# A change to a kernel

A Trainium2 kernel in raw Bass. Each change is traced through the code before it is run; then its result is given, and at the end why.

## The inputs

From the reference program:

~~~python
D_MODEL = 1024
BATCH = 1
SEQ = 512
DEPTH = 2
N_MIXERS = 2
SSM_GROUP = 16
SSM_GROUPS = D_MODEL // SSM_GROUP
SSM_STATE = 64
DT_MIN = 1e-3
DT_MAX = 1e-1
SSM_C_STD = 0.5
SB_HEADS = 16
SB_HEAD_DIM = D_MODEL // SB_HEADS
Q_BLOCK = 128
FFN_HIDDEN = -(-8 * D_MODEL // (3 * 256)) * 256
DEEPNORM_ALPHA = (2 * DEPTH) ** 0.25
DEEPNORM_BETA = (8 * DEPTH) ** -0.25
LN_EPS = 1e-5
N_SSM_LAYERS = (DEPTH + 1) // 2
N_SB_LAYERS = DEPTH // 2
A_GROUPS = 8
A_GROUP_DIM = 64
A_WIDTH = A_GROUPS * A_GROUP_DIM
A_CHUNK = 128
B_HEADS = 8
B_HEAD_DIM = 64
B_WIDTH = B_HEADS * B_HEAD_DIM
B_BRANCHES = ((128, 1), (512, 4), (2048, 16))
B_BLOCK = 128
C_HEADS = 4
C_DK = 128
C_DV = 256
C_GATE_RANK = 16
C_TAU = 16.0
C_CHUNK = 64
D_FF = 2816
CONV_W = 3
EPS = 1e-6
NEG = -1e30
N_EVEN = (DEPTH + 1) // 2
N_ODD = DEPTH // 2
EVEN_IN = 2 * A_WIDTH + 3 * B_WIDTH
ODD_IN = 2 * C_HEADS * C_DK + 2 * C_HEADS * C_DV + C_GATE_RANK
_drawn_inputs = setup_inputs
def setup_inputs(seed=0):
    out = dict(first_inputs(seed))
    for name, value in second_inputs(seed + 1).items():
        if name != "x":
            out[name + "_2"] = value
    return out
def setup_inputs(seed=0):
    import zlib
    import numpy as np
    out = dict(_drawn_inputs(seed))
    spreads = {}
    factors = {'ssm_a_re': 8.0,
     'ev_a_ln_g_2': 3.069,
     'ev_a_ln_b_2': 8.0,
     'ev_q_g_2': 8.0,
     'ev_k_g_2': 8.0,
     'ffn_conv_b_2': 6.837}
    for name, (base, spread) in spreads.items():
        noise = np.random.default_rng([zlib.crc32(name.encode()), seed]).standard_normal(out[name].shape)
        drawn = base * np.exp(spread * noise) if base else spread * noise
        out[name] = __import__('jax').numpy.asarray(drawn.astype(out[name].dtype))
    for name, factor in factors.items():
        out[name] = (out[name] * factor).astype(out[name].dtype)
    return out
~~~

## The kernel

This version passes the check below. Parts that the changes do not touch are left out, as marked.

~~~python
import math
from contextlib import ExitStack
import concourse.bass as bass
from concourse import mybir
ALU = mybir.AluOpType
ACT = mybir.ActivationFunctionType
AX = mybir.AxisListType
F32 = mybir.dt.float32
F32R = mybir.dt.float32r
I32 = mybir.dt.int32
P = 128
SEQ = 512
D = 1024
DC = D // P
TT = SEQ // P
# ... lines 16 to 50 left out
def plan_stages():
# ... lines 52 to 59 left out
    stages, it, part, evac, pair = {}, 0, 0, 4, DC
    for row in rows:
        s = Stage(*row)
        s.it0, s.part0, s.evac0, s.pair0 = it, part, evac, pair
# ... lines 64 to 70 left out
def build_blocks(nc, t, out):
    ST = plan_stages()
    run = list(ST)
    with ExitStack() as ctx:
# ... lines 75 to 79 left out
        def at(name, shape, offset, dtype=F32):
            return nc.alloc_sbuf_tensor_at(name, shape, dtype, offset=offset)
# ... lines 82 to 89 left out
        def sem(name):
            return ctx.enter_context(nc.semaphore(name))
        psum = ctx.enter_context(nc.psum_tensor("psum", [P, 8, 512], F32))
        bank = [psum[:, i, :] for i in range(8)]
# ... lines 94 to 98 left out
        xhi, xhi_at = new("x_hi", [P, DC, SEQ], F32R)
        xlo, _ = new("x_lo", [P, DC, SEQ], F32R)
        res, res_at = new("residual", [P, DC, SEQ])
        hhi, hid_at = new("hidden_hi", [P, FC, SEQ], F32R)
# ... lines 103 to 107 left out
        ident, _ = new("ident", [P, P])
# ... lines 109 to 146 left out
        x_f = at("x_feat", [P, DC, SEQ], xhi_at)
        states = at("states", [P, NCH, 4, 2, 8], xhi_at + 16 * KB)
        c_st = at("c_stage", [P, 2, 8, GP], xhi_at)
        x_perm = at("x_by_group", [P, 32, TAU, GH], xhi_at + 16 * KB)
# ... lines 151 to 180 left out
        v_t = at("v_tok", [P, TT, D], res_at)
# ... lines 182 to 186 left out
        after, _ = new("mask_after", [P, P])
# ... lines 188 to 207 left out
        stat = at("even_stats", [P, 128], tmp_at + 15 * KB + 512)
        gv_stats, gv_mv = stat[:, 0:24].rearrange("p (n k) -> p n k", n=TT), stat[:, 24:32].rearrange("p (n k) -> p n k", n=TT)
        gv_rs = stat[:, 32:36]
        neg_max = stat[:, 40:48].rearrange("p (b n) -> p b n", b=2)
        den = stat[:, 48:56].rearrange("p (b n) -> p b n", b=2)
        rden = stat[:, 56:64].rearrange("p (b n) -> p b n", b=2)
# ... lines 214 to 219 left out
        gvt = at("gla_v_tok", [P, TT, D], hid_at + 16 * KB)
# ... lines 221 to 231 left out
        wga = at("gate_w", [P, DC, P], tmp_at)
        wga_hi = at("gate_w_hi", [P, DC, P], tmp_at + 4 * KB, F32R)
        wga_lo = at("gate_w_lo", [P, DC, P], tmp_at + 8 * KB, F32R)
        gst = at("gla_states", [P, 2, GLA_CHUNKS, GLA_DV], tmp_at)
        sq_odd = at("gla_squares", [P, 2, SEQ], hid_at + 56 * KB)
        o_rs = at("gla_rstd", [P, 2, SEQ], hid_at + 60 * KB)
# ... lines 238 to 244 stand in the diff
        act_out, zhi_done = sem("act_out"), sem("zhi_done")
        hid_ready = sem("hid_ready")
        ld_a, ld_b, ld_c, ld_x, ld_d, ld_prm = (sem(f"ld_{n}") for n in "a b c x d prm".split())
        consts, dve_link, act_link = sem("consts"), sem("dve_link"), sem("act_link")
        a_rows, tr_a, tr_b, tr_c, tr_prm = (sem(n) for n in "a_rows tr_a tr_b tr_c tr_prm".split())
        c_copied, tr_u, u_copied = (sem(n) for n in "c_copied tr_u u_copied".split())
        skip_ready, toe_early, toe_late, toe_pool = (sem(n) for n in "skip_ready toe_early toe_late toe_pool".split())
        trig_in, trig_out = sem("trig_in"), sem("trig_out")
        bb_ready, lam_ready, v_ready, tr_v, vt_copied = (
            sem(n) for n in "bb_ready lam_ready v_ready tr_v vt_copied".split())
        w_ready, pool_link, k_done, k_copied, toe_zero = (
            sem(n) for n in "w_ready pool_link k_done k_copied toe_zero".split())
        s_in, s_copied, tr_x, xhi_done, scan_done = (
            sem(n) for n in "s_in s_copied tr_x xhi_done scan_done".split())
        y_done, y_copied, tr_y, gelu_done = (sem(n) for n in "y_done y_copied tr_y gelu_done".split())
        x_ready, x_permuted = sem("x_ready"), sem("x_permuted")
        ln_sums, ln_xc, ln_sq, ln_sq_used, ln_n, ln_a, ln_hi = (
            sem(n) for n in "ln_sums ln_xc ln_sq ln_sq_used ln_n ln_a ln_hi".split())
        shift_done, ln_shifted, dev_sq, ln_m2, ln_var = (
            sem(n) for n in "shift_done ln_shifted dev_sq ln_m2 ln_var".split())
        neg_ready, z_done, abs_done, exp_done, ln_part, sp_done, sums_done = (
            sem(n) for n in "neg_ready z_done abs_done exp_done ln_part sp_done sums_done".split())
        cs_done, w_done, o_done, o_hi, o_ready = (sem(n) for n in "cs_done w_done o_done o_hi o_ready".split())
        ld_even, tab_done, ws_tr, ws_copied, ws_ready, s4_ready, tables = (
            sem(n) for n in "ld_even tab_done ws_tr ws_copied ws_ready s4_ready tables".split())
        ev_link, gv_link, qk_sq, qk_ms, qk_ln, qk_rstd, gv_var, gv_rstd, gv_scaled, gv_gained, vn_ready = (
            sem(n) for n in "ev_link gv_link qk_sq qk_ms qk_ln qk_rstd gv_var gv_rstd gv_scaled gv_gained vn_ready".split())
        gm_done, gm_copied, gm_hi, gm_ready = (sem(n) for n in "gm_done gm_copied gm_hi gm_ready".split())
        qn_ready, vb_staged, sc_done, sm_done, mx_done, pexp, den_done, pn_done, tr_p, pt_copied, pv_done, b_hi, b_ready, step_link = (
            sem(n) for n in ("qn_ready vb_staged sc_done sm_done mx_done pexp den_done pn_done tr_p pt_copied pv_done "
                             "b_hi b_ready step_link").split())
        ld_odd, wga_zero, wga_hi_s, wga_ready, ga_done, ga_copied, la_done, la_lin, la_link, ln_a1, cum_done = (
            sem(n) for n in ("ld_odd wga_zero wga_hi_s wga_ready ga_done ga_copied la_done la_lin la_link ln_a1 cum_done").split())
        ek_done, gq_done, en_done, gkt_done, last_done, es_done, gks_done, tr_k, kt_copied, at_done, at_ready = (
            sem(n) for n in ("ek_done gq_done en_done gkt_done last_done es_done gks_done tr_k kt_copied at_done at_ready").split())
        kv_done, st_ready, st_link, go_done, go_copied, go_sq, go_ms, go_link, go_hi, go_ready = (
            sem(n) for n in ("kv_done st_ready st_link go_done go_copied go_sq go_ms go_link go_hi go_ready").split())
        conv_a, conv_b, rms_t, tr_out, out_rows = (
# ... lines 283 to 289 stand in the diff
            def link(ins):
                count[0] += 1
                ins.then_inc(s, 1)
                eng.wait_ge(s, count[0])
            return link
        norm_stage = {0: "ssm_out", 1: "down0", 2: "w_o", 3: "down1", 5: "ev_out", 6: "cdown0", 7: "od_out"}
        def chunk_done(n, c):
            return ST[norm_stage[n]].evac0 + c + 1
# ... lines 298 to 303 left out
        def tile_source(name, i, half, first=0):
            if name == "glu":
                return wcols(t["ssm_w_glu"][0], i * 256 + (first * 256 + (1 - half) * D))
# ... lines 307 to 313 left out
            if name in ("down0", "down1", "cdown0", "cdown1"):
# ... lines 315 to 317 left out
            w, col = {
                "q": ("sb_w_qkv", 0), "k": ("sb_w_qkv", D), "v": ("sb_w_qkv", 2 * D),
# ... lines 320 to 328 left out
        TOE_EARLY = {"sp": (0, 5), "act": (5, TAU)}
        TOE_LATE = {"sp": (0, 4), "pool": (4, TAU)}
# ... lines 331 to 335 left out
        def _(sp):
            sp.dma_start(a_st[:, 0, :], t["ssm_a_re"][0].rearrange("(j g) p -> j (g p)", g=2)).then_inc(ld_a, 16)
            sp.dma_start(a_st[:, 1, :], t["ssm_a_im"][0].rearrange("(j g) p -> j (g p)", g=2)).then_inc(ld_a, 16)
            sp.dma_start(dt_st[:, :], t["ssm_log_dt"][0].rearrange("(j g) -> j g", g=2)).then_inc(ld_a, 16)
            for ri, name in enumerate(("ssm_b_re", "ssm_b_im")):
                sp.dma_start(b_st[:, ri, :], t[name][0].rearrange("(j g) p h -> j (g p h)", g=2)).then_inc(ld_b, 16)
            xv = t["x"][0].rearrange("(c s) (hf f) -> hf c s f", s=TAU, hf=2)
            for hf in range(2):
                sp.dma_start(xnat[hf * 64:hf * 64 + 64, :, :], xv[hf]).then_inc(ld_x, 16)
            for dup in range(2):
                sp.dma_start(d_st[:, dup, :], t["ssm_d"][0].rearrange("(g h) -> g h", h=GH)).then_inc(ld_d, 16)
            row = 0
            for name in ("ln_mix_g", "ln_mix_b", "ln_ffn_g", "ln_ffn_b", "norm_mix_g_2", "norm_ffn_g_2"):
                sp.dma_start(prm_st[row:row + 2 * DC, :], t[name].rearrange("l (c p) -> (l c) p", p=P)).then_inc(ld_prm, 16)
                row += 2 * DC
            sp.dma_start(conv_st[0:TAPS * FC, :, :],
                         t["ffn_conv_w_2"].rearrange("l k (c p) -> (k c) l p", p=P)).then_inc(ld_prm, 16)
            sp.dma_start(conv_st[TAPS * FC:CROW, :, :],
                         t["ffn_conv_b_2"].rearrange("l (c p) -> c l p", p=P)).then_inc(ld_prm, 16)
            sp.dma_start(small_st[0:4, :], t["od_b_a_2"][0].rearrange("(c p) -> c p", p=P)).then_inc(ld_prm, 16)
            sp.dma_start(small_st[4:6, :], t["od_head_g_2"][0].rearrange("(c p) -> c p", p=P)).then_inc(ld_prm, 16)
            for row, name in ((6, "ev_q_g_2"), (7, "ev_k_g_2")):
                for dup in range(2):
                    sp.dma_start(small_st[row:row + 1, dup * HD:(dup + 1) * HD], t[name]).then_inc(ld_prm, 16)
            sp.wait_ge(k_copied, 2)
            sp.wait_ge(toe_zero, 1)
            for s in range(*TOE_EARLY["sp"]):
                toeplitz_rows(sp, s, 0, toe_early)
            sp.wait_ge(s_copied, 8)
            sp.dma_start(tile_view(wst, "glu", 0), tile_source("glu", 0, 0)).then_inc(w_landed[0], 16)
            sp.wait_ge(k_copied, 4)
            for s in range(*TOE_LATE["sp"]):
                toeplitz_rows(sp, s, 1, toe_late)
            sp.dma_start(tile_view(wst, "glu", 1), tile_source("glu", 0, 1)).then_inc(w_landed[1], 16)
            for name in run:
                st = ST[name]
                first = 1 if st.it0 == 0 else 0
                with sp.Fori(0, st.iters - first) as i:
                    for half in range(2):
# ... lines 375 to 384 stand in the diff
            link(nc.gpsimd.memset(ident[:, :], 0.0))
            nc.gpsimd.affine_select(out=ident[:, :], in_=ident[:, :], compare_op=ALU.not_equal, fill=1.0, base=0,
                                    pattern=[[-1, P]], channel_multiplier=1).then_inc(consts, 1)
            link(nc.gpsimd.memset(after[:, :], 1.0))
            nc.gpsimd.affine_select(out=after[:, :], in_=after[:, :], compare_op=ALU.is_gt, fill=0.0, base=0,
                                    pattern=[[1, P]], channel_multiplier=-1).then_inc(consts, 1)
# ... lines 391 to 399 left out
            for n, i in enumerate((0, 1, 4, 5, 2, 3, 6, 7)):
                js = slice(i * 4, i * 4 + 4)
# ... lines 402 to 427 left out
            def deviation_sums(n):
                pool.wait_ge(evac_done, chunk_done(n, 1))
                sum_link(nc.gpsimd.tensor_tensor(acc, res[:, 0, :], res[:, 1, :], ALU.add))
                pool.wait_ge(shift_done, n + 1)
                for c in range(1, DC - 1):
# ... lines 433 to 436 left out
                    sum_link(nc.gpsimd.tensor_tensor(acc, res[:, 0, :] if c == 1 else acc, res[:, c, :], ALU.add))
# ... lines 438 to 440 left out
            def square_sums(n):
                for c in range(DC - 1):
                    pool.wait_ge(evac_done, chunk_done(n, c))
                    chunk = res[:, c, :]
# ... lines 445 to 505 left out
        def _(pe):
            pe.wait_ge(consts, 1)
            pe.wait_ge(a_rows, 1)
            for n in range(3):
                mm = nc.tensor.transpose(bank[0][:, n * PAIRS:(n + 1) * PAIRS], a_st[:, n, :], ident[0:PAIRS, 0:PAIRS])
            mm.then_inc(tr_a, 1)
            pe.wait_ge(ld_b, 32)
            for ri in range(2):
                rows = b_st[:, ri, :].rearrange("j (q h) -> j h q", h=GH)
                for h in range(GH):
                    mm = nc.tensor.transpose(bank[1 + ri][:, h * PAIRS:(h + 1) * PAIRS], rows[:, h, :],
                                             ident[0:PAIRS, 0:PAIRS])
# ... lines 518 to 546 left out
            nc.tensor.transpose(bank[3][:, small0:small0 + SROW], small_st[:, :], ident[0:SROW, 0:SROW]).then_inc(tr_prm, 1)
# ... lines 548 to 574 left out
            def state_inputs(n):
                pe.wait_ge(vt_copied, 2 * (n + 1))
                if n == 0:
                    pe.wait_ge(prm_copied, 2)
# ... lines 579 to 587 left out
            def kernel_rows(part):
                if part == 0:
# ... lines 590 to 593 left out
                pe.wait_ge(w_ready, 4 * part + 4)
                for b in (2 * part, 2 * part + 1):
                    for q in range(4):
                        dst = bank[2 + b % 2][q * 32:q * 32 + GH, :].rearrange("p (s t h) -> p s t h", s=4, t=TAU)[:, :, 0, :]
                        nc.tensor.matmul(dst, ident[:, q * 32:q * 32 + GH], skip_diag[:, b * 4:(b + 1) * 4, :], start=True,
                                         stop=False, skip_group_check=True)
                for swap in range(2):
                    for s in range(4):
                        for ri, w in enumerate((w_re, w_im)):
                            for q in range(4):
                                b = 2 * part + ((q % 2) ^ swap)
# ... lines 605 to 672 left out
            def feature_stage(name, xh, xl, ready, shift_of=None, before=None, order=tuple(range(DC))):
                st = ST[name]
                dst = [bank[u].rearrange("p (a t) -> p a t", a=4) if callable(xh) else bank[u] for u in range(4)]
                def bank_free(i, b):
                    if st.evacs == 2:
                        pe.wait_ge(evac_done, i * 2 + (st.evac0 + b % 2 - 1))
                    else:
                        pe.wait_ge(evac_done, i * 4 + (st.evac0 + b - 3))
                pe.wait_ge(evac_done, st.evac0)
                def units4(i, between=None):
                    pe.wait_ge(wlo_done, i * 2 + (st.it0 * 2 + 1))
                    wh, wl = tile_view(whi, name, 0), tile_view(wlo, name, 0)
                    for k in order:
                        if between is not None:
# ... lines 687 to 700 left out
                        bank_free(i, 2 + u)
                        products(dst[2 + u], name, 1, u * P, DC, xh, xl, 0, True, True).then_inc(part_done, 1)
                if shift_of is None:
                    with pe.Fori(0, st.iters) as i:
                        units4(i)
                else:
# ... lines 707 to 725 stand in the diff
                    with pe.Fori(0, pairs // 2) as i:
                        units2(i)
                    shift(shift_of)
                    with pe.Fori(0, pairs // 2) as i:
                        units2(i + pairs // 2)
            def shift(n):
# ... lines 732 to 737 left out
            def norm(n):
# ... lines 739 to 748 left out
                nc.tensor.matmul(bank[5], ones_mean[:, :], res[:, DC - 1, :], start=False, stop=True).then_inc(ln_sums, 1)
# ... lines 750 to 752 left out
            def token_stage(name, xh, xl, early=None):
                st = ST[name]
                pe.wait_ge(evac_done, st.evac0)
                def units8(i, between):
                    for half in range(2):
                        pe.wait_ge(wlo_done, i * 2 + (st.it0 * 2 + half + 1))
                        wh, wl = tile_view(whi, name, half), tile_view(wlo, name, half)
                        for n in range(TT):
                            pe.wait_ge(evac_done, i * 8 + (st.evac0 + 4 * half + n - 7))
# ... lines 762 to 768 left out
                            if between is not None and half == 1 and n == 0:
                                between()
                if early is None:
                    with pe.Fori(0, st.iters) as i:
# ... lines 773 to 776 left out
            def stick_scores(h):
# ... lines 778 to 784 left out
                half = slice((h % 2) * 64, (h % 2) * 64 + 64)
# ... lines 786 to 789 left out
                for j in range(TT):
                    own = slice(j * P, (j + 1) * P)
# ... lines 792 to 801 left out
            def stick_sums(h):
                flat = psum[:, 4 * (h % 2):4 * (h % 2) + 3, :].rearrange("p b n -> p (b n)")
                sp = stick[h % 6]
                pe.wait_ge(sp_done, 2 * h + 1)
                nc.tensor.matmul(flat[:, 0:SEQ], neg_up_to[:, :], sp[:, 0:SEQ], start=False, stop=True, skip_group_check=True)
                pe.wait_ge(sp_done, 2 * h + 2)
                for j in range(TT - 1):
                    mm = nc.tensor.matmul(flat[:, REST[j]:REST[j] + P], neg_ones[:, :], sp[:, (j + 1) * P:(j + 2) * P],
                                          start=False, stop=True, skip_group_check=True)
                mm.then_inc(cs_done, 1)
                for c0, c1 in ((512, 1024), (1024, STICK)):
                    nc.tensor.matmul(flat[:, c0:c1], neg_up_to[:, :], sp[:, c0:c1], start=False, stop=True,
                                     skip_group_check=True)
                pe.wait_ge(sums_done, 3 * h + 3)
                for to, c0, c1 in ((REST[1] + P, 2 * P, 3 * P), (REST[0] + P, 0, 2 * P)):
                    mm = nc.tensor.matmul(flat[:, to:to + c1 - c0], neg_ones[:, :], drop_sum[:, h % 2, c0:c1], start=False,
                                          stop=True, skip_group_check=True)
                mm.then_inc(cs_done, 1)
            def stick_mix(p, part):
                pe.wait_ge(w_done, 4 * p + 3 + part)
                if part == 0:
# ... lines 823 to 885 left out
            def dilated_attention():
# ... lines 887 to 924 left out
                with pe.Fori(0, HEADS_B // 4 - 1) as i:
# ... lines 926 to 939 left out
            def linear_attention():
# ... lines 941 to 949 left out
                for n in range(TT):
                    for h in range(GLA_HEADS):
                        mm = nc.tensor.transpose(bank[n][:, h * P:(h + 1) * P], gks[:, h, n * P:(n + 1) * P], ident[:, :])
# ... lines 953 to 955 left out
                def chunk_products(h):
                    if h > 0:
                        pe.wait_ge(st_ready, h * GLA_CHUNKS)
                    for hf in range(2):
                        rows = slice(hf * 64, hf * 64 + 64)
# ... lines 961 to 967 left out
                def outputs(h):
                    pe.wait_ge(st_ready, (h + 1) * GLA_CHUNKS)
                    if h >= 2:
                        pe.wait_ge(go_link, 2 * (h - 2) + 1)
                    for dv in range(2):
# ... lines 973 to 975 left out
                        cols = slice(h * GLA_DV + dv * P, h * GLA_DV + (dv + 1) * P)
# ... lines 977 to 979 left out
                        for n in range(GLA_CHUNKS):
                            to = slice(n * GLA_CHUNK, (n + 1) * GLA_CHUNK)
# ... lines 982 to 990 left out
                for h in range(GLA_HEADS):
# ... lines 992 to 995 left out
                    outputs(h)
                mean_square_head(GLA_HEADS - 1)
            for name in run:
# ... lines 999 to 1007 left out
                elif name == "down0":
                    down_stage(name, 1)
# ... lines 1010 to 1022 left out
                elif name == "down1":
                    down_stage(name, 3)
# ... lines 1025 to 1036 left out
                    pe.wait_ge(gm_copied, 4)
                    token_stage(name, xhi, xlo)
                    dilated_attention()
                elif name == "ev_out":
                    feature_stage(name, xhi, xlo, lambda k: (gm_ready, k + 1) if k < 4 else (b_ready, k - 4 + 2))
                    norm(5)
                elif name in ("conv0", "conv1"):
# ... lines 1044 to 1060 stand in the diff
                elif name == "od_k":
                    feature_stage(name, xhi, xlo, lambda k: (x_ready, 6 * DC + k + 1))
                    gate_up()
                elif name == "od_v":
                    pe.wait_ge(la_lin, GLA_HEADS)
                    token_stage(name, xhi, xlo)
# ... lines 1067 to 1073 left out
        def _(act):
# ... lines 1075 to 1083 left out
            for ri in range(2):
                act.wait_ge(tr_c, ri + 1)
                nc.scalar.copy(ct[:, ri, :, :], bank[3 + ri].rearrange("p (j h) -> p j h", h=GH)).then_inc(c_copied, 1)
            act.wait_ge(ld_x, 32)
            for k in range(TAU):
                ins = nc.scalar.copy(x_perm[:, :, k, :], xnat[:, TAU - 1 - k, :].rearrange("p (g h) -> p g h", h=GH))
            ins.then_inc(x_permuted, 1)
            for b in range(8):
                act.wait_ge(tr_u, b + 1)
                nc.scalar.copy(uu[:, b * 8:(b + 1) * 8, :],
                               bank[u_bank[b % 3]].rearrange("p (g c) -> p g c", g=8)).then_inc(u_copied, 1)
            act.wait_ge(tr_prm, 1)
            nc.scalar.copy(prm[:, :], bank[3][:, 0:small0 + SROW]).then_inc(prm_copied, 1)
            act.wait_ge(tr_prm, 2)
            nc.scalar.copy(skip_cols, bank[4][:, 0:16]).then_inc(prm_copied, 1)
            def x_high(f):
                act.wait_ge(tr_x, f + 1)
                nc.scalar.copy(x_f[:, f, :].rearrange("p (c s) -> p s c", s=TAU),
                               bank[f % 2].rearrange("p (s c) -> p s c", s=TAU)).then_inc(xhi_done, 1)
            def copy_states(n):
# ... lines 1104 to 1106 left out
                nc.scalar.copy(dst, src).then_inc(s_copied, 1)
            def copy_rows(b):
                act.wait_ge(k_done, b // 2 * 2 + 2)
                nc.scalar.copy(k_rows[:, :, b * 4:(b + 1) * 4, :],
                               bank[2 + b % 2].rearrange("p (g t h) -> p t g h", g=4, t=TAU)).then_inc(k_copied, 1)
            for n in range(8):
                if n >= 2:
                    act.wait_ge(s_in, n - 1)
                for r, ri in enumerate((1, 0)):
                    i = 2 * n + r
                    act.wait_ge(tr_v, i + 1)
                    nc.scalar.copy(vt[n % 2][:, ri, :, :], bank[i % 3].rearrange("p (j n) -> p j n", j=4)).then_inc(vt_copied, 1)
# ... lines 1119 to 1132 left out
            nc.scalar.copy(whi[:, 0, :], wst[:, 0, :]).then_inc(whi_done, 1)
            copy_rows(2)
            copy_rows(3)
            def copy_y(b):
                act.wait_ge(y_done, b // 2 * 2 + 2)
                y = xnat[:, :, (b // 2) * P:(b // 2 + 1) * P].rearrange("p s (g h) -> p g s h", g=8)[:, b % 2::2, :, :]
                nc.scalar.copy(y, bank[b % 4].rearrange("p (g s h) -> p g s h", g=4, s=TAU)).then_inc(y_copied, 1)
# ... lines 1140 to 1146 left out
            def split(it, half, wait_parts):
                act.wait_ge(w_landed[half], it * 16 + 16)
                if wait_parts is not None:
                    act.wait_ge(part_done, wait_parts)
                nc.scalar.copy(whi[:, half, :], wst[:, half, :]).then_inc(whi_done, 1)
            def stage_loop(name, body):
# ... lines 1153 to 1158 left out
                if st.iters > last:
                    with act.Fori(0, st.iters - last) as i:
# ... lines 1161 to 1163 left out
            def gate_stage(name, func):
                st = ST[name]
                def body(i, split_next):
                    split_next(0)
                    for u in range(2):
                        act.wait_ge(part_done, i * 4 + (st.part0 + u + 1))
                        act.wait_ge(evac_done, i * 2 + (st.evac0 + u - 1))
# ... lines 1171 to 1178 left out
            def split_stage_held(name):
                st = ST[name]
                parts = st.parts // 2
                with act.Fori(0, st.iters - 1) as i:
# ... lines 1183 to 1185 left out
            def layer_norm(n, affine):
# ... lines 1187 to 1192 left out
                for c in range(DC + 1):
                    if c < DC:
                        act.wait_ge(ln_n, n * DC + c + 1)
                        g, b = (prm[:, col + c:col + c + 1] for col in affine)
                        if n < 3:
                            nc.scalar.activation(xhi[:, c, :], res[:, c, :], ACT.Identity, bias=b, scale=g).then_inc(ln_hi, 1)
                        nc.scalar.activation(res[:, c, :], res[:, c, :], ACT.Identity, bias=b, scale=g).then_inc(ln_a, 1)
                    if n == 3 and c > 0:
# ... lines 1201 to 1203 left out
                        nc.scalar.activation(sq[:, (c - 1) % 2, :], res[:, c - 1, :], ACT.Square).then_inc(ln_sq, 1)
            def rms_norm(n):
                if n > 4:
# ... lines 1207 to 1209 left out
                    nc.scalar.activation(sq[:, 0, :], res[:, DC - 1, :], ACT.Square).then_inc(ln_sq, 1)
# ... lines 1211 to 1214 left out
                for c in range(DC):
                    act.wait_ge(rms_t, (n - 4) * DC + c + 1)
                    nc.scalar.copy(xhi[:, c, :], scaled[c % 2]).then_inc(ln_hi, 1)
# ... lines 1218 to 1220 left out
            def stick_exp(h, part):
                act.wait_ge(abs_done, 2 * h + part + 1)
                a = stick[h % 6][:, STICK_PARTS[part]]
                nc.scalar.activation(a, a, ACT.Exp).then_inc(exp_done, 1)
            def stick_ln(h, part):
                act.wait_ge(exp_done, 2 * h + part + 1)
                a = stick[h % 6][:, STICK_PARTS[part]]
                nc.scalar.activation(a, a, ACT.Ln, bias=one_col[:, 0:1]).then_inc(ln_part, 1)
            def stick_weights(h, part):
                act.wait_ge(cs_done, 2 * h + part + 1)
                act.wait_ge(sums_done, 3 * h + 3)
                z = psum[:, 4 * (h % 2):4 * (h % 2) + 3, :].rearrange("p b n -> p (b n)")
                nc.scalar.activation(stick[h % 6][:, STICK_PARTS[part]], z[:, STICK_PARTS[part]], ACT.Exp).then_inc(w_done, 1)
# ... lines 1234 to 1275 left out
            def conv_stage(name):
                st = ST[name]
                layer = int(name[-1])
                def body(i, split_next):
                    split_next(0)
                    for u in range(2):
                        act.wait_ge(part_done, i * 4 + (st.part0 + u + 1))
                        act.wait_ge(evac_done, i * 2 + (st.evac0 + u - 1))
                        nc.scalar.activation(tmp_a[:, u, :], bank[u], ACT.Identity, bias=tap(layer, TAPS, i * 2 + u),
                                             scale=tap(layer, TAPS - 1, i * 2 + u)).then_inc(conv_a, 1)
                    for u in range(2):
                        act.wait_ge(conv_b, i * 2 + (st.evac1 - st.evac0) * layer + (u + 1))
# ... lines 1288 to 1290 left out
            def even_tables():
                for n in range(2):
                    act.wait_ge(ws_tr, n + 1)
                    nc.scalar.copy(ws_t[:, 4 * n:4 * n + 4, :], bank[5 + n].rearrange("p (g s) -> p g s", g=4)).then_inc(ws_copied, 1)
# ... lines 1295 to 1310 left out
            def dilated_attention():
# ... lines 1312 to 1322 left out
                def copy_turned(h):
                    act.wait_ge(tr_p, h + 1)
                    act.wait_ge(pv_done, h + 1)
                    nc.scalar.copy(prob_t[:, :], psum[:, 4:7, :].rearrange("p b n -> p (b n)")[:, 0:STICK]).then_inc(pt_copied, 1)
# ... lines 1327 to 1336 left out
                with act.Fori(0, HEADS_B // 4 - 1) as i:
# ... lines 1338 to 1355 left out
            def linear_attention():
                for n in range(TT):
                    act.wait_ge(tr_k, n + 1)
                    nc.scalar.copy(gks_t[:, n, :, :], bank[n].rearrange("p (h d) -> p h d", h=GLA_HEADS)).then_inc(kt_copied, 1)
                def rstd_head(h):
                    act.wait_ge(go_ms, h + 1)
                    if h >= 2:
                        act.wait_ge(go_hi, 2 * h - 2)
                    nc.scalar.activation(o_rs[:, h % 2, :], bank[4 + 2 * (h % 2)], ACT.Ln, bias=eps_rms[:, 0:1],
                                         scale=1.0 / GLA_DV).then_inc(go_link, 1)
                    act.wait_ge(go_link, 2 * h + 1)
                    nc.scalar.activation(o_rs[:, h % 2, :], o_rs[:, h % 2, :], ACT.Exp, scale=-0.5).then_inc(go_link, 1)
                for h in range(GLA_HEADS):
                    for dv in range(2):
                        m = 2 * h + dv
                        act.wait_ge(go_done, m + 1)
                        nc.scalar.copy(go[:, m, :], bank[4 + m % 4]).then_inc(go_copied, 1)
# ... lines 1373 to 1389 left out
            for name in run:
# ... lines 1391 to 1431 left out
                elif name == "od_q":
                    split_stage(name)
                    act.wait_ge(ga_done, 1)
                    nc.scalar.copy(ga_t[:, :], bank[4]).then_inc(ga_copied, 1)
# ... lines 1436 to 1449 left out
                    nc.scalar.preload_act_table(ACT.Silu)
                    conv_stage(name)
                elif name in ("cdown0", "cdown1"):
                    if name == "cdown0":
                        nc.scalar.preload_act_table_set(LN_EXP)
                        split_stage_held(name)
# ... lines 1456 to 1466 stand in the diff
                    nc.scalar.preload_act_table_set(LN_EXP)
                    linear_attention()
                elif name == "od_out":
                    nc.scalar.preload_act_table_set(LN_EXP)
                    split_stage_held(name)
                    rms_norm(7)
        @block.vector
        def _(dve):
            link = linker(dve, dve_link)
            V = nc.vector
            V.memset(ones_mean[:, :], 1.0 / D)
# ... lines 1478 to 1480 left out
            for half in range(2):
                rows, other = slice(half * 64, half * 64 + 64), slice(64 - half * 64, 128 - half * 64)
# ... lines 1483 to 1500 left out
            def ts(o, a, c1, c2, op0, op1):
                link(V.tensor_scalar(o, a, c1, c2, op0, op1))
# ... lines 1503 to 1522 left out
            for part in TWO_PI:
                stt(s(10), s(11), -part, s(10), ALU.mult, ALU.add)
# ... lines 1525 to 1529 left out
            V.tensor_copy(ident_r[:, :], ident[:, :])
            V.tensor_scalar(not_past[:, :], after[:, :], -1.0, 2.0 ** 100, ALU.add, ALU.mult).then_inc(mask_rounded, 1)
            link(V.tensor_reduce(same_row, ident[:, :].rearrange("p (a h) -> p h a", h=GH), AX.X, ALU.add))
# ... lines 1533 to 1579 left out
            for n in range(8):
                js = slice(n * 4, n * 4 + 4)
# ... lines 1582 to 1594 left out
                if n == 1:
                    dve.wait_ge(prm_copied, 2)
# ... lines 1597 to 1680 left out
            def gate_stage(name, m0):
                st = ST[name]
                def body(i, split_next):
                    split_next(0)
                    for u in range(2):
# ... lines 1686 to 1688 left out
                        dve.wait_ge(evac_done, i * 2 + (st.evac0 + u + 1))
# ... lines 1690 to 1700 left out
            def square(n, c):
# ... lines 1702 to 1707 left out
                V.tensor_tensor(dev_slot[c], res[:, c, :], res[:, c, :], ALU.mult).then_inc(dev_sq, 1)
# ... lines 1709 to 1733 left out
            def down_stage(name, n=None):
                st = ST[name]
                def unit(i, u, ahead, late=False):
                    split(i + (st.it0 + u + 1), 0)
                    dve.wait_ge(part_done, i * 2 + (st.part0 + 2 * u + 2))
                    if late:
                        dve.wait_ge(ln_shifted, n * DC + i + u + 1)
                    residual(bank[u], i + u, n)
                    if late:
                        square(n, i + u)
                    if ahead:
                        split(i + (st.it0 + u + 1), 1)
                looped = st.iters // 2 if n is not None and n < 4 else st.iters - 2
                with dve.Fori(0, looped // 2) as i:
                    for u in range(2):
                        unit(i * 2, u, True)
                if n is not None and n < 4:
                    shift(n)
                    for c in range(looped, DC):
                        unit(c - c % 2, c % 2, c < DC - 1, True)
                elif n is not None:
                    for u in range(2):
                        unit(looped, u, u == 0)
                else:
                    unit(looped, 0, True)
                    dve.wait_ge(part_done, st.part1)
                    residual(bank[1], DC - 1, n)
# ... lines 1761 to 1763 left out
            def norm(n):
# ... lines 1765 to 1767 left out
                def centre(c):
                    V.tensor_tensor(res[:, c, :], res[:, c, :], mean, ALU.subtract).then_inc(ln_xc, 1)
                def low(m):
                    dve.wait_ge(ln_a, n * DC + m + 1)
                    V.tensor_tensor(xlo[:, m, :], res[:, m, :], xhi[:, m, :].bitcast(F32), ALU.subtract).then_inc(x_ready, 1)
# ... lines 1773 to 1775 left out
                for c in range(DC):
                    dve.wait_ge(ln_xc, n * DC + c + 1)
                    V.tensor_tensor(res[:, c, :], res[:, c, :], rstd_all, ALU.mult).then_inc(ln_n, 1)
# ... lines 1779 to 1807 left out
            def stick_abs(h):
                z = psum[:, 4 * (h % 2):4 * (h % 2) + 3, :].rearrange("p b n -> p (b n)")
                for part in range(2):
                    dve.wait_ge(z_done, 2 * h + part + 1)
                    V.tensor_scalar(stick[h % 6][:, STICK_PARTS[part]].bitcast(I32), z[:, STICK_PARTS[part]].bitcast(I32), SIGN, None,
                                    ALU.bitwise_or).then_inc(abs_done, 1)
            def stick_soft(h):
                z = psum[:, 4 * (h % 2):4 * (h % 2) + 3, :].rearrange("p b n -> p (b n)")
                sp = stick[h % 6]
                for part in range(2):
                    dve.wait_ge(ln_part, 2 * h + part + 1)
# ... lines 1819 to 1824 left out
                V.tensor_tensor(total[:, 2 * P:3 * P], sp[:, REST[2]:REST[2] + P], sp[:, 3 * P:4 * P], ALU.add).then_inc(sums_done, 1)
                V.tensor_tensor(total[:, 0:P], sp[:, REST[1]:REST[1] + P], sp[:, 2 * P:3 * P], ALU.add).then_inc(sums_done, 1)
# ... lines 1827 to 1880 left out
            def conv_stage(name):
# ... lines 1882 to 1884 left out
                def body(i, split_next):
# ... lines 1886 to 1893 left out
                    for u in range(2):
# ... lines 1895 to 1897 left out
                        dve.wait_ge(evac_done, i * 2 + (st.evac0 + u + 1))
# ... lines 1899 to 1942 left out
            def dilated_attention(values):
# ... lines 1944 to 1959 left out
                def stage_pair(i, pp):
                    for dst, c0, g in ((qn_pair, 0, q_gain), (kn_pair, 4, k_gain)):
                        c = bass.ds(i * 2 + (c0 + pp), 1)
# ... lines 1963 to 1983 left out
                with dve.Fori(0, HEADS_B // 4 - 1) as i:
# ... lines 1985 to 2011 left out
            def linear_attention():
# ... lines 2013 to 2029 left out
                def put_head(h):
                    dve.wait_ge(go_link, 2 * h + 2)
                    for dv in range(2):
                        m = 2 * h + dv
                        V.scalar_tensor_tensor(go[:, m, :], go[:, m, :], head_gain[:, dv:dv + 1], o_rs[:, h % 2, :],
                                               ALU.mult, ALU.mult).then_inc(go_hi, 1)
                        dve.wait_ge(go_hi, m + 1)
# ... lines 2037 to 2045 left out
            for name in run:
# ... lines 2047 to 2053 left out
                elif name == "down0":
                    down_stage(name, 1)
# ... lines 2056 to 2068 left out
                elif name == "down1":
                    down_stage(name, 3)
# ... lines 2071 to 2083 left out
                    out_stage(name, 5)
                    rms(5, 80)
                elif name in ("conv0", "conv1"):
                    conv_stage(name)
                elif name == "cdown0":
                    down_stage(name, 6)
# ... lines 2090 to 2101 stand in the diff
                    copy_stage(name, gk, 1.0)
                    cumulate()
                elif name == "od_v":
                    token_stage(name, gvt)
                    decayed()
                elif name == "od_r":
# ... lines 2108 to 2119 left out
def kernel(**inputs):
# ... lines 2121 to 2130 left out
    out = nc.dram_tensor("out_0_dram", (1, SEQ, D), _mybir.dt.float32, kind="ExternalOutput").ap()
# ... lines 2132 to 2134 left out
~~~

## The check

Each version is built for the chip and then run in the instruction-level simulator with its race detector on. The run must end, and the outputs must be finite and agree with the reference within bounds. A version can fail by a data race, a semaphore race, a deadlock, NaN or inf, wrong values, a read of memory that it has not written, or a refusal by the build. The simulator fills memory that was never written with NaN and refuses most reads of bytes that still belong to an earlier tile.

## Change 1, to the kernel above

~~~diff
--- before.py
+++ after.py
@@ -238,7 +238,10 @@
         decay = d_bc[:, 0:GLA_HEADS * GLA_CHUNKS].rearrange("p (h n) -> p h n", h=GLA_HEADS)
         chunk_mask, _ = new("chunk_mask", [P, P])
         keep_sum = at("keep_sum", [P, SEQ], hid_at + 78 * KB)
-        out_t = at("out_tok", [P, TT, D], hid_at)
+        out_t = at("out_tok", [P, TT, D], xhi_at)
+        OUT_PARTS = (slice(0, 512), slice(512, 896), slice(896, 1024))
+        out_bank = [[bank[n] for n in (2, 3, 4, 5)], [bank[n] for n in (6, 7, 2, 3)]]
+        out_last = bank[4]
         w_landed = [sem("w_landed0"), sem("w_landed1")]
         whi_done, wlo_done = sem("whi_done"), sem("wlo_done")
         part_done, evac_done = sem("part_done"), sem("evac_done")
@@ -283,7 +286,7 @@
             sem(n) for n in "conv_a conv_b rms_t tr_out out_rows".split())
         acc_link = sem("acc_link")
         mask_ones, mask_rounded = sem("mask_ones"), sem("mask_rounded")
-        prm_copied, out_done = sem("prm_copied"), sem("out_done")
+        prm_copied, out_done, last_rows = sem("prm_copied"), sem("out_done"), sem("last_rows")
         block = ctx.enter_context(nc.Block())
         def linker(eng, s):
             count = [0]
@@ -375,10 +378,14 @@
                         source = tile_source(name, i, half, first)
                         sp.wait_ge(wlo_done, i * 2 + ((st.it0 + first) * 2 + half - 1))
                         sp.dma_start(tile_view(wst, name, half), source).then_inc(w_landed[half], 16)
-            for n in range(TT):
-                sp.wait_ge(out_rows, n + 1)
-                sp.dma_start(out[0, n * P:(n + 1) * P, :], out_t[:, n, :]).then_inc(out_done, 16)
-            sp.wait_ge(out_done, TT * 16)
+            for part in range(2):
+                for n in range(TT):
+                    sp.wait_ge(out_rows, part * TT + n + 1)
+                    sp.dma_start(out[0, n * P:(n + 1) * P, OUT_PARTS[part]], out_t[:, n, OUT_PARTS[part]]).then_inc(out_done, 16)
+            sp.wait_ge(last_rows, 1)
+            sp.dma_start(out[0].rearrange("(n p) f -> p n f", p=P)[:, :, OUT_PARTS[2]],
+                         out_t[:, :, OUT_PARTS[2]]).then_inc(out_done, 16)
+            sp.wait_ge(out_done, (2 * TT + 1) * 16)
         @block.gpsimd
         def _(pool):
             link = linker(pool, pool_link)
@@ -707,19 +714,44 @@
                     units4(0, before)
                     shift(shift_of)
                     units4(1)
-            def down_stage(name, shift_of=None):
+            def turn_out(part, n):
+                c0, c1 = OUT_PARTS[part].start // P, OUT_PARTS[part].stop // P
+                for c in range(c0, c1):
+                    mm = nc.tensor.transpose(out_bank[part][n][:, (c - c0) * P:(c - c0 + 1) * P],
+                                             res[:, c, n * P:(n + 1) * P], ident[:, :])
+                mm.then_inc(tr_out, 1)
+            def turn_out_last():
+                pe.wait_ge(out_rows, TT)
+                for n in range(TT):
+                    mm = nc.tensor.transpose(out_last[:, n * P:(n + 1) * P], res[:, DC - 1, n * P:(n + 1) * P], ident[:, :])
+                mm.then_inc(tr_out, 1)
+            def down_stage(name, shift_of=None, outputs=False):
                 st = ST[name]
                 pe.wait_ge(evac_done, st.evac0)
-                def units2(i):
+                def units2(i, outputs=False):
                     for u in range(2):
                         pe.wait_ge(evac_done, i * 2 + (st.evac0 + u - 1))
                         for half in range(2):
+                            if outputs and u == 1 and half == 0:
+                                pe.wait_ge(evac_done, st.evac0 + DC - 2)
+                                for n in range(TT):
+                                    turn_out(0, n)
+                            if outputs and u == 1 and half == 1:
+                                pe.wait_ge(evac_done, st.evac0 + DC - 1)
+                                for n in range(TT):
+                                    if n >= 2:
+                                        pe.wait_ge(out_rows, n - 1)
+                                    turn_out(1, n)
                             pe.wait_ge(hid_ready, st.pair0 - (1 - half) * DOWN_K)
                             pe.wait_ge(wlo_done, i * 4 + ((st.it0 + u) * 2 + half + 1))
                             mm = products(bank[u][:, :], name, half, 0, DOWN_K, hhi, hlo, half * DOWN_K, half == 0, half == 1)
                             mm.then_inc(part_done, 1)
                 pairs = st.iters // 2
-                if shift_of is None:
+                if outputs:
+                    with pe.Fori(0, pairs - 1) as i:
+                        units2(i)
+                    units2(pairs - 1, True)
+                elif shift_of is None:
                     with pe.Fori(0, pairs) as i:
                         units2(i)
                 else:
@@ -1044,17 +1076,12 @@
                     chunks0 = (5 if name == "conv0" else 7) * DC
                     feature_stage(name, xhi, xlo, lambda k: (x_ready, chunks0 + k + 1))
                 elif name in ("cdown0", "cdown1"):
-                    down_stage(name)
+                    down_stage(name, None, name == "cdown1")
                     if name == "cdown0":
                         norm(6)
                     else:
                         pe.wait_ge(evac_done, ST[name].evac1)
-                        for n in range(TT):
-                            for c in range(DC):
-                                mm = nc.tensor.transpose(bank[2 * n + c // 4][:, (c % 4) * P:(c % 4 + 1) * P],
-                                                         res[:, c, n * P:(n + 1) * P], ident[:, :])
-                                if c % 4 == 3:
-                                    mm.then_inc(tr_out, 1)
+                        turn_out_last()
                 elif name == "od_q":
                     feature_stage(name, xhi, xlo, lambda k: (x_ready, 6 * DC + k + 1))
                     gate_low()
@@ -1456,11 +1483,12 @@
                         rms_norm(6)
                     else:
                         split_stage(name)
-                        for n in range(2 * TT):
-                            if n % 2 == 0:
-                                continue
-                            act.wait_ge(tr_out, n + 1)
-                            nc.scalar.copy(out_t[:, n // 2, 512:1024], bank[n]).then_inc(go_link, 1)
+                        for part in range(2):
+                            columns = OUT_PARTS[part]
+                            for n in range(TT):
+                                act.wait_ge(tr_out, part * TT + n + 1)
+                                nc.scalar.copy(out_t[:, n, columns],
+                                               out_bank[part][n][:, 0:columns.stop - columns.start]).then_inc(out_rows, 1)
                 elif name == "od_r":
                     nc.scalar.preload_act_table(ACT.Silu)
                     feature_stage(name, ACT.Silu, gr)
@@ -2090,12 +2118,8 @@
                     rms(6, 72)
                 elif name == "cdown1":
                     down_stage(name)
-                    for n in range(TT):
-                        dve.wait_ge(tr_out, 2 * n + 1)
-                        V.tensor_copy(out_t[:, n, 0:512], bank[2 * n]).then_inc(go_hi, 1)
-                        dve.wait_ge(go_hi, DC + n + 1)
-                        dve.wait_ge(go_link, DC + n + 1)
-                        V.memset(stat[:, 0:1], 0.0).then_inc(out_rows, 1)
+                    dve.wait_ge(tr_out, 2 * TT + 1)
+                    V.tensor_copy(out_t[:, :, OUT_PARTS[2]], out_last.rearrange("p (n f) -> p n f", n=TT)).then_inc(last_rows, 1)
                 elif name == "od_q":
                     copy_stage(name, gq, 128 ** -0.5)
                 elif name == "od_k":
~~~

### Trace

1. The hunks in order.
 - Layout: `out_t` moves from `hid_at` to `xhi_at` (4 × 1024 × 4 = 16 KiB per partition). `OUT_PARTS` is columns 0:512, 512:896, 896:1024. `out_bank` is banks 2,3,4,5 and then 6,7,2,3; `out_last` is bank 4.
 - Semaphores: `last_rows` is added.
 - SP: eight row stores gated by `out_rows` 1..8, one strided store gated by `last_rows`, and a final wait of 144.
 - PE: `turn_out`, `turn_out_last`, and `down_stage` with `outputs`, whose last pair is peeled and has transposes inside it. The old 32 transposes after the stage go.
 - ACT: eight copies that increment `out_rows`.
 - DVE: one copy of the last columns. The old copies, the `go_hi`/`go_link` waits and the memset go.

2. New home of `out_t`. `xhi` is [P, 8, 512] of 4-byte elements, exactly 16 KiB, so `out_t` covers it and does not reach `xlo`. Does anyone still need `xhi`? Its last printed reader is conv1's `feature_stage(name, xhi, xlo, ...)` on PE. The first write is ACT's copy behind `act.wait_ge(tr_out, 1)`. That increment sits on a PE transpose issued after every conv1 matmul, and the Trainium skill's TensorE page says matmuls start and complete in program order. DVE's reads of `xhi` for `xlo` end before `x_ready`, on which PE waited in conv1, so they are ordered as well. cdown1's own products read `hhi` and `hlo`, which is why leaving `hid_at` matters: the old address would be overwritten under unit 7's matmuls. The printed aliases of this area (`x_f`, `c_st`) belong to the SSM phase. Aliases in left-out lines cannot be seen.

3. PE loop. `st.iters` is 8 (DVE walks chunks 0..7 with two `part_done` each), so `pairs` is 4. `Fori(0, 3)` runs units 0..5, and `units2(3, True)` runs units 6 and 7. For the peeled trip, the bank wait is evac0+5 at u=0 and evac0+6 at u=1. The `wlo_done` wait is `12 + (it0+u)*2 + half + 1`, the value the loop would have had at i=3. `hid_ready` is independent of i. cdown0 takes the `elif shift_of is None` branch as before.

4. Are the chunks ready when turned? Part 0 takes chunks 0..3 after `evac_done >= evac0 + 6`, meaning chunks 0..5 are written. Part 1 takes c0=4, c1=7, so chunks 4, 5, 6, after `evac0 + 7`, and chunk 6 is the seventh evacuation by `chunk_done`'s rule evac0+c+1. At part 0 DVE may be writing `res[:, 6, :]`, disjoint from chunks 0..3. Chunk 7 is turned only after `ST[name].evac1`, which is evac0+8. Each read has its producer's count.

5. PSUM banks. cdown1 accumulates in banks 0 and 1 only. Banks 2 and 3 were conv1's, and `pe.wait_ge(evac_done, st.evac0)` at entry covers their readers. Banks 4..7 were last touched by norm and attention work that precedes conv1's `x_ready`. Part 0 fills 2,3,4,5. Part 1 n=0,1 fills 6,7. n=2 wants bank 2 and waits for `out_rows >= 1`, the ACT copy of part 0 n=0, which read bank 2. n=3 wants bank 3 and waits for 2, its reader. `turn_out_last` wants bank 4, read by copy number 3, and waits for 4. Later ACT copies touch 6,7,2,3, so DVE's read of bank 4 meets no other engine.

6. Does a transpose between half 0 and half 1 of unit 7 damage bank 1's open accumulation? The skill's PSUM page clears bits over the written bank and quadrants only. The transposes write banks 6, 7, 2 and 3 there, so bank 1's bits and partial sum stay. Within an output bank four (or three) transposes fill disjoint 128-column ranges; clearing bits leaves data already written, and nothing accumulates there. ACT reads 512 of 512 or 384 of 384 written columns, so bank 6's unwritten tail is never read.

7. Could PE's wait for `out_rows` inside unit 7 close a cycle? ACT makes its output copies after `split_stage(name)`. The last split is for unit 7, and its buffer `whi[half]` needs unit 6's parts at most, which PE has already signalled. The stage has no successor, and `stage_loop` shows `st.iters - last` trips; the exact tail is left out. If ACT's tail waited on part1 there would be a cycle, but no printed line shows that, and a split with no next tile has nothing to wait for. Then ACT waits for `tr_out` 1, already issued by PE, and copies.

8. DVE side of the same question. `unit(6, 0, True)` splits unit 7 half 0, waits for parts of unit 6 (part0+14), evacuates chunk 6, and splits half 1. PE's wait for evac0+7 therefore needs only unit 6's parts, which it has issued. DVE's last wait in `down_stage` is `st.part1`, reached when PE finishes half 1. The half-1 `wlo_done` comes from DVE after evacuation 7, with no wait on ACT's output copies. No cycle.

9. Counts. `tr_out`: 4 + 4 + 1 = 9. ACT waits for 1..8, DVE for `2 * TT + 1` = 9. `out_rows`: eight increments, all by ACT, whose queue the skill calls strict FIFO; SP waits for 1..8 and PE for 1, 2, 4. `last_rows`: one. `out_done`: 9 × 16 = 144 = `(2 * TT + 1) * 16`, and only the full total is awaited, so shared DMA increments are harmless.

10. Stores. The row store is [128, 512] or [128, 384] on both sides. The last is `out[0]` as p n f with columns 896:1024, [128, 4, 128], against `out_t[:, :, 896:1024]` of equal shape; SBUF partitions stay in dim 0. The three column ranges cover 0..1023 once. DVE writes 896:1024 while SP reads 0:896, disjoint.

11. Operands and names. ACT and DVE may read fp32 PSUM and write SBUF. `out_last.rearrange("p (n f) -> p n f", n=TT)` gives [P, 4, 128], matching. `outputs` in `down_stage` is local, apart from `linear_attention`'s helper. Printed semaphores rise from about 155 to about 156, under 256. SBUF use does not grow.

12. Removed waits. `go_hi` and `go_link` ordered the old two-engine copy before the memset signal. Each copy now carries its own increment, and cdown1 is the last stage, so nothing later counts those semaphores.

13. Weighing. No fault is found in the printed lines. The riskiest new access is PE's rewriting of banks 2 and 3 for part 1 while ACT drains part 0, closed by `pe.wait_ge(out_rows, n - 1)`. The remaining risk is the unseen tail of `split_stage`. The forecast is that the version passes.

Verdict before the run: it passes the check (chance of passing: 88 in 100).

### Result

The version passed the check. It also gave the right result on a Trainium2 chip.

## Why change 1 passed

A near version failed with a semaphore race:

~~~text
SemaphoreRace: DVE (I-12229) increments semaphore 249:out_rows from 8 to 9 and is not ordered after SP (I-783)'s wait for it >= 5, which can be met by Activation (I-9367) (incremented it to 5) and also by this update: on hardware the wait may pass after either.
~~~

From that version to this one:

~~~diff
--- before.py
+++ after.py
@@ -287,5 +287,5 @@
         acc_link = sem("acc_link")
         mask_ones, mask_rounded = sem("mask_ones"), sem("mask_rounded")
-        prm_copied, out_done = sem("prm_copied"), sem("out_done")
+        prm_copied, out_done, last_rows = sem("prm_copied"), sem("out_done"), sem("last_rows")
         block = ctx.enter_context(nc.Block())
         def linker(eng, s):
@@ -383,5 +383,5 @@
                     sp.wait_ge(out_rows, part * TT + n + 1)
                     sp.dma_start(out[0, n * P:(n + 1) * P, OUT_PARTS[part]], out_t[:, n, OUT_PARTS[part]]).then_inc(out_done, 16)
-            sp.wait_ge(out_rows, 2 * TT + 1)
+            sp.wait_ge(last_rows, 1)
             sp.dma_start(out[0].rearrange("(n p) f -> p n f", p=P)[:, :, OUT_PARTS[2]],
                          out_t[:, :, OUT_PARTS[2]]).then_inc(out_done, 16)
@@ -2120,5 +2120,5 @@
                     down_stage(name)
                     dve.wait_ge(tr_out, 2 * TT + 1)
-                    V.tensor_copy(out_t[:, :, OUT_PARTS[2]], out_last.rearrange("p (n f) -> p n f", n=TT)).then_inc(out_rows, 1)
+                    V.tensor_copy(out_t[:, :, OUT_PARTS[2]], out_last.rearrange("p (n f) -> p n f", n=TT)).then_inc(last_rows, 1)
                 elif name == "od_q":
                     copy_stage(name, gq, 128 ** -0.5)
~~~

Two engines produce the output rows, and this is where the change could most easily have broken. ACT makes eight copies, each with `.then_inc(out_rows, 1)`. SP waits for 1 to 8 through `sp.wait_ge(out_rows, part * TT + n + 1)`. DVE copies the last 128 columns.

DVE's copy needs only `dve.wait_ge(tr_out, 2 * TT + 1)`. PE's ninth increment in turn needs only `pe.wait_ge(out_rows, TT)` with TT = 4 (part 1 needs 1 and 2) and the last evacuation. Nothing therefore orders DVE's copy after ACT's copies 5 to 8, or after SP's waits for them.

The near version let DVE increment `out_rows` too. The message names this pair: DVE I-12229 against SP I-783's wait for >= 5, meant for Activation I-9367. On a chip, DVE's increment could stand in for ACT's fifth, and SP could store a part-1 block before its copy (likely, not run).

Here DVE's copy carries `.then_inc(last_rows, 1)` and SP has `sp.wait_ge(last_rows, 1)`. `out_rows` has one in-order incrementer, so each threshold identifies its copy. The rule comes from the message; ACT's strict FIFO comes from the Trainium skill's PSUM and TensorE pages.

The trace in hindsight. Step 9 decided it: "eight increments, all by ACT", with `last_rows` incremented once. It did not say what sharing the semaphore would cause.

The recount agrees: 9 `tr_out`, 8 `out_rows`, 9 × 16 = 144, and 155 then 156 printed semaphores. Step 11's "under 256" is true of the count but leaves out where numbering starts. The message gives `out_rows`, the 150th printed, number 249, so `last_rows`, six later, would likely be 255.

Step 7 rested on the unseen tail of `split_stage` and guessed that the final split waits for nothing further. Step 2 left unseen aliases of `xhi` open. The simulator pass settles both doubts for the simulator; the chip run gave the right result.

To carry over. When a store loop waits on rising values of one semaphore and a copy on another engine is added, check whether that copy's increment is ordered, for every earlier wait, after that wait or after the increments that it counts. If it is ordered after neither and could stand in for one of those increments, give it a wait that orders it so, or its own semaphore.
